# A change to a kernel

A Trainium2 kernel in raw Bass. Each change is traced through the code before it is run; then its result is given, and at the end why.

## The inputs

From the reference program:

~~~python
D_MODEL = 1024
BATCH = 1
SEQ = 256
DEPTH = 2
HEAD_DIM = 64
N_HEADS_A = 8
N_HEADS_B = 8
N_KV_B = 2
GQA_GROUP = N_HEADS_B // N_KV_B
DILATED_BRANCHES = ((128, 1), (512, 4), (2048, 16))
SWA_WINDOW = 128
BLK = 128
ROPE_THETA = 10000.0
D_FF = 3584
N_EXPERTS = 8
TOP_K = 2
RMS_EPS = 1e-5
WIDTH_A = N_HEADS_A * HEAD_DIM
WIDTH_B = N_HEADS_B * HEAD_DIM
KV_WIDTH_B = N_KV_B * HEAD_DIM
MIX_WIDTH = WIDTH_A + WIDTH_B
IN_SIZES = (WIDTH_A, WIDTH_A, WIDTH_A, WIDTH_B, KV_WIDTH_B, KV_WIDTH_B)
IN_WIDTH = sum(IN_SIZES)
IN_SPLITS = tuple(int(c) for c in np.cumsum(IN_SIZES)[:-1])
N_DENSE = (DEPTH + 1) // 2
N_MOE = DEPTH // 2
DEPTH_2 = 1
CTX_LEN = 256
GRID_W = 64
N_HEADS = 8
D_ATTN = N_HEADS * 2 * HEAD_DIM
D_HYENA = D_MODEL
SHORT_CONV = 3
FILTER_EMB = 33
FILTER_ORDER = 64
DECAY_TARGET = 1e-2
FAST_DECAY_PCT = 0.3
SLOW_DECAY_PCT = 1.5
D_FF_2 = 2816
Q_BLOCK = 128
N_MOD = 9
N_PROJ = 3 * D_HYENA + 3 * D_ATTN + 2 * D_MODEL
EPS = 1e-6
_drawn_inputs = setup_inputs
def setup_inputs(seed=0):
    out = dict(first_inputs(seed))
    for name, value in second_inputs(seed + 1).items():
        if name != "x":
            out[name + "_2"] = value
    return out
def setup_inputs(seed=0):
    import zlib
    import numpy as np
    out = dict(_drawn_inputs(seed))
    spreads = {}
    factors = {'mix_norm_a': 3.757,
     'mix_norm_b': 3.913,
     'sinks': 4.783,
     'ffn_norm': 3.191,
     'final_norm': 2.795,
     'b_ada_2': 3.733,
     'norm_g_2': 4.8,
     'hy_conv_b_2': 36.881,
     'filt_b1_2': 4.479,
     'filt_b2_2': 4.377,
     'filt_b3_2': 3.135,
     'filt_freq_2': 8.0,
     'lambda_k1_2': 24.632,
     'subln_g_2': 64.0,
     'lambda_q2_2': 3.835,
     'lambda_k2_2': 6.613}
    for name, (base, spread) in spreads.items():
        noise = np.random.default_rng([zlib.crc32(name.encode()), seed]).standard_normal(out[name].shape)
        drawn = base * np.exp(spread * noise) if base else spread * noise
        out[name] = jnp.asarray(drawn.astype(out[name].dtype))
    for name, factor in factors.items():
        out[name] = (out[name] * factor).astype(out[name].dtype)
    return out
~~~

## The kernel

This version passes the check below. Parts that the changes do not touch are left out, as marked.

~~~python
import math
from contextlib import ExitStack
import numpy as np
import concourse.bass as bass
from concourse import mybir
F32 = mybir.dt.float32
F32R = mybir.dt.float32r
I32 = mybir.dt.int32
U32 = mybir.dt.uint32
ALU = mybir.AluOpType
ACT = mybir.ActivationFunctionType
X = mybir.AxisListType.X
# ... lines 13 to 16 left out
TILES = SEQ // P
# ... lines 18 to 21 left out
NE = 8
# ... lines 23 to 38 left out
def shape_constants():
# ... lines 40 to 59 left out
    parts["iota"] = np.broadcast_to(np.arange(P), (P, P))
    parts["before"] = np.triu(np.ones((P, P)), 1)
    parts["row"] = np.arange(P)[:, None] + P * np.arange(2 * TILES)[None, :]
    first = {k: v for k, v in parts.items()}
# ... lines 64 to 74 left out
    tt = t[:, None]
# ... lines 76 to 111 left out
    return pack(first) + pack(parts)
def build(nc, t, out, AT1, N1, AT2, N2):
    ctx = ExitStack()
    with ctx:
        def sb(name, shape, dt=F32):
            return ctx.enter_context(nc.sbuf_tensor(name, shape, dt))
        def sem(name):
            return ctx.enter_context(nc.semaphore(name))
# ... lines 120 to 156 left out
        small = sb("small", [P, 512])
        idx8 = sb("idx8", [P, TILES, 8], U32)
        gates = sb("gates", [P, NE, TILES])
# ... lines 160 to 212 left out
        chosen = ar(2816, TILES, NE)
# ... lines 214 to 252 left out
            c = 2 * (i % 4)
            return kT2[:, c:c + 2, SEQ:2 * SEQ] if i < 4 else qT2[:, c:c + 2, :] if i < 8 else kT2[:, c:c + 2, 0:SEQ]
        ps = ctx.enter_context(nc.psum_tensor("ps", [P, 8, 512], F32))
        def k1(name):
            o, n = AT1[name]
            return c1[:, o:o + n]
        def k2(name):
            o, n = AT2[name]
            return c2[:, o:o + n]
        ident = k1("ident")
        ones = k1("ones")
        ident_in, consts_in, vecs_in, ctx_in, rows_in, pos_in = (sem(n) for n in ("ident_in", "consts_in", "vecs_in", "ctx_in", "rows_in", "pos_in"))
        x_in = [sem(f"x_in{tt}") for tt in range(TILES)]
        c2_in, w4_in, filt_in, rope2_in = (sem(n) for n in ("c2_in", "w4_in", "filt_in", "rope2_in"))
        A_full = [[sem(f"A_full{s}{h}") for h in range(2)] for s in range(2)]
        B_full = [sem(f"B_full{s}") for s in range(2)]
        A_lo_free = sem("A_lo_free")
        tile_done = sem("tile_done")
        vt_done, vt_copied, c_silu = sem("vt_done"), sem("vt_copied"), sem("c_silu")
        row_copied, spread, spread_copied, gain_in, pool_step, mods_ready = (sem(n) for n in ("row_copied", "spread", "spread_copied", "gain_in", "pool_step", "mods_ready"))
        act_step, dve_step = sem("act_step"), sem("dve_step")
        ang_ready, table_ready = sem("ang_ready"), sem("table_ready")
        x_ready, x_tile, eps_ready = sem("x_ready"), sem("x_tile"), sem("eps_ready")
        pn_std, pn_xn, pn_tp, pn_hi, pn_lo = (sem(n) for n in ("pn_std", "pn_xn", "pn_tp", "pn_hi", "pn_lo"))
        nrm_std, nrm_xn, nt_tp, nt_act, nt_dve = (sem(n) for n in ("nrm_std", "nrm_xn", "nt_tp", "nt_act", "nt_dve"))
        pj_act, pj_dve = sem("pj_act"), sem("pj_dve")
        silu_done, h_ready, tp_done, hdT_ready, down_done, acc_free = (sem(n) for n in ("silu_done", "h_ready", "tp_done", "hdT_ready", "down_done", "acc_free"))
        A_high, A_split = sem("A_high"), sem("A_split")
# ... lines 281 to 287 stand in the diff
        rt_done, rt_ready, rt_exp = sem("rt_done"), sem("rt_ready"), sem("rt_exp")
        slot_mm, most_ready, col_ready, sel_ready = (sem(n) for n in ("slot_mm", "most_ready", "col_ready", "sel_ready"))
        cleared, placed, put, rows_back = (sem(n) for n in ("cleared", "placed", "put", "rows_back"))
        gathered, xg_ready, named, unnamed, gcol_kept, scattered = (sem(n) for n in ("gathered", "xg_ready", "named", "unnamed", "gcol_kept", "scattered"))
        results_in = [sem(f"results_in{c}") for c in range(2)]
        f_mm, f_arg, f_sin, f_dec, f_h = (sem(n) for n in ("f_mm", "f_arg", "f_sin", "f_dec", "f_h"))
        k_mm, k_copied, rn_mm, rn_read = sem("k_mm"), sem("k_copied"), sem("rn_mm"), sem("rn_read")
        z_used, ut_tp, ut_copied, u_mm, y_ready, i_mm, i_used = (sem(n) for n in ("z_used", "ut_tp", "ut_copied", "u_mm", "y_ready", "i_mm", "i_used"))
        lam_ready, sl_sq, sl_std = sem("lam_ready"), sem("sl_sq"), sem("sl_std")
        s2_mm, s2_max, s2_exp, s2_p, s2_tp, s2_pt, s2_pv, s2_o = (sem(n) for n in ("s2_mm", "s2_max", "s2_exp", "s2_p", "s2_tp", "s2_pt", "s2_pv", "s2_o"))
        gates_open = sem("gates_open")
        y_mixed = sem("y_mixed")
        xh_high, xh_low, z_first, i_lin, u_high, u_split = (sem(n) for n in ("xh_high", "xh_low", "z_first", "i_lin", "u_high", "u_split"))
        o_scaled, ot_tp, ot_hi, ot_lo = (sem(n) for n in ("o_scaled", "ot_tp", "ot_hi", "ot_lo"))
        wo_std, x_mixed, pn_plain, fin_std, x_out, gated, acc_half, squared = (sem(n) for n in ("wo_std", "x_mixed", "pn_plain", "fin_std", "x_out", "gated", "acc_half", "squared"))
        out_done = sem("out_done")
        a, b, s, f, ja, jd, q, xc = 0, 0, 0, 0, 0, 0, 0, 0
        ph = {}
        A_LANDED, TILES_THROUGH, landed, through = [], [], [[0, 0], [0, 0]], 0
        SPLIT = {}
        def take(nb, loads, tiles):
            nonlocal a, through
            for _ in range(nb):
                landed[a % 2][0] += 16 * loads
                A_LANDED.append(landed[a % 2][0])
                through += tiles
                TILES_THROUGH.append(through)
                a += 1
# ... lines 316 to 390 left out
        def pairs(eng, nb, first=0, straight=False):
            lo, hi = first // 2, nb // 2
# ... lines 393 to 414 left out
        def unit_landed(p, e, i, u):
            if isinstance(e, int) and isinstance(i, int):
                return A_LANDED[p["a"] + e * p["nb"] + 2 * i + u]
            return e * (8 * p["nb"]) + i * 16 + A_LANDED[p["a"] + u]
        def ffn_count(p, T, e, i, u, tt, back=0):
            return e * (2 * p["nb"]) + i * 4 + (2 * u + (tt + 1) * (2 // T) - 2 * back + p["s"])
        def thru(p, T, e, i, u, tt, back=0):
            return ffn_count(p, T, e, i, u, tt, back) + (p["td"] - p["s"])
        def started(v):
            return not isinstance(v, int) or v > 0
# ... lines 425 to 431 left out
        class Chain:
            def __init__(self, eng, sm):
                self.eng, self.sm, self.n = eng, sm, 0
            def done(self, ins):
                ins.then_inc(self.sm, 1)
                self.n += 1
                self.eng.wait_ge(self.sm, self.n)
        block = ctx.enter_context(nc.Block())
        @block.sync
        def _(sp):
# ... lines 442 to 449 left out
            def load_A(a, n, w, width=BW, first=0):
                v = w2d(w)
                for h in range(2):
# ... lines 453 to 455 left out
                    sp.dma_start(ringA[:, a % 2, sl, 0:width], v[:, sl, bass.ds(n * BW + first, width)]).then_inc(A_full[a % 2][h], 16)
            def load_proj(p, w, first=0):
                for n in range(p["nb"]):
                    load_A(p["a"] + n, n, w, first=first)
# ... lines 460 to 462 left out
            def load_ffn(p, wg, wu, wd, e=0, ring=None, also=None):
                nb = p["nb"]
                vd = wd.rearrange("(k p) n -> p k n", p=P)
                def A(n, i, u):
                    a0 = p["a"] + u
                    for h in range(2):
                        if isinstance(i, int) and i == 0 and a0 - 2 not in SPLIT:
                            half_free(a0, h)
                        else:
                            sp.wait_ge(A_split, e * (2 * nb) + i * 4 + (2 * (p["q"] + u) - 3 + h))
                        sl = slice(4 * h, 4 * h + 4)
                        sp.dma_start(ringA[:, a0 % 2, sl, 0:FB], w2d(wg)[:, sl, bass.ds(n * FB, FB)]).then_inc(A_full[a0 % 2][h], 16)
                        sp.dma_start(ringA[:, a0 % 2, sl, FB:BW], w2d(wu)[:, sl, bass.ds(n * FB, FB)]).then_inc(A_full[a0 % 2][h], 16)
                def B(n, i, u):
                    b0 = p["b"] + u
                    v = e * nb + i * 2 + (b0 - 1)
                    if started(v):
                        sp.wait_ge(B_low, v)
                    sp.dma_start(ringB[:, b0 % 2, :, :], vd[:, bass.ds(n * 2, 2), :]).then_inc(B_full[b0 % 2], 16)
# ... lines 482 to 487 left out
                B(0, 0, 0)
                A(2, 1, 0)
                B(1, 0, 1)
                A(3, 1, 1)
                B(2, 1, 0)
                with sp.Fori(2, nb // 2) as i:
                    A(i * 2, i, 0)
                    B(i * 2 - 1, i - 1, 1)
                    A(i * 2 + 1, i, 1)
                    B(i * 2, i, 0)
                m = nb // 2
                if nb % 2:
                    A(nb - 1, m, 0)
                    B(nb - 2, m - 1, 1)
                    B(nb - 1, m, 0)
                else:
                    B(nb - 1, m - 1, 1)
            def load_experts(p, wg, wu, wd):
                nb = p["nb"]
                def A(e, i, u):
                    a0 = p["a"] + u
                    for h in range(2):
                        if isinstance(e, int) and e == 0 and isinstance(i, int) and i == 0:
                            half_free(a0, h)
                        else:
                            sp.wait_ge(A_split, e * (2 * nb) + i * 4 + (2 * (p["q"] + u) - 3 + h))
                        sl = slice(4 * h, 4 * h + 4)
                        sp.dma_start(ringA[:, a0 % 2, sl, :], w2d((wg, wu)[u](e))[:, sl, bass.ds(i * BW, BW)]).then_inc(A_full[a0 % 2][h], 16)
                def B(e, i, u):
                    n, b0 = i * 2 + u, p["b"] + u
                    v = e * nb + i * 2 + (b0 - 1)
# ... lines 519 to 525 stand in the diff
                            B(e, i - 1, u)
                def rows_of_next(e):
# ... lines 528 to 534 stand in the diff
                    pairs_of(e, 4, nb // 2)
                def start(e):
# ... lines 537 to 542 stand in the diff
                with sp.Fori(1, NE - 1) as e:
                    start(e)
                    rest(e)
                start(NE - 1)
                pairs_of(NE - 1, 1, nb // 2)
                B(NE - 1, nb // 2 - 1, 0)
                return lambda: B(NE - 1, nb // 2 - 1, 1)
            rows = [("attn_norm", 16), ("ffn_norm", 16), ("mix_norm_a", 8), ("mix_norm_b", 8), ("norm_g_2", 48),
                    ("c_2", 8), ("c_ctx_2", 8), ("hy_bias_2", 8)]
            at = 0
            for tt in range(TILES):
                sp.dma_start(x[:, tt, :], t["x"][tt * P:(tt + 1) * P, :]).then_inc(x_in[tt], 16)
            sp.dma_start(c1[:, 0:P], t["const1"][:, 0:P]).then_inc(ident_in, 16)
            for n, r in rows:
                sp.dma_start(vst[at:at + r, 0, :], t[n].rearrange("(r q) -> r q", q=P)).then_inc(vecs_in, 16)
                at += r
            sp.dma_start(vst[0:72, 1, :], t["hy_conv_w_2"].rearrange("(r q) -> r q", q=P)).then_inc(vecs_in, 16)
            sp.dma_start(vst[72:96, 1, :], t["hy_conv_b_2"].rearrange("(r q) -> r q", q=P)).then_inc(vecs_in, 16)
            sp.dma_start(vst[0:72, 2, :], t["b_ada_2"].rearrange("(r q) -> r q", q=P)).then_inc(vecs_in, 16)
            load_A(ph["in0"]["a"], 0, t["w_in"][0:D, :])
            sp.dma_start(c1[:, P:N1], t["const1"][:, P:N1]).then_inc(consts_in, 16)
            sp.dma_start(posi[:, :], t["positions"].rearrange("(t p) -> p t", p=P), allow_slow_non_contiguous=True).then_inc(pos_in, 16)
            for l in range(2):
                wi = t["w_in"][l * D:(l + 1) * D, :]
                p = ph[f"in{l}"]
                for n in range(5):
                    if l or n:
                        load_A(p["a"] + n, n, wi, FB if n == 4 else BW)
# ... lines 571 to 586 left out
            kvc = lambda n: load_A(ph["kvc"]["a"] + n, n % 2, t["w_in_2"], first=(5 if n < 2 else 4) * D)
# ... lines 588 to 622 left out
        def _(pe):
# ... lines 624 to 676 left out
            def project(p, lhs, bank=lambda u, tt: 4 + 2 * u + tt, last_cols=BW, between=None):
# ... lines 678 to 681 left out
                for n, i, u in pairs(pe, nb, straight=not p["ja"]):
                    a0 = p["a"] + u
                    cols = last_cols if nb % 2 and isinstance(n, int) and n == nb - 1 else BW
                    for tt in range(T):
                        if not (isinstance(n, int) and n < 2):
# ... lines 687 to 696 left out
            def feed(p, lhs, T, e=0, ready=None, xsm=None, after=None, head=1, leads=True, drains=True, rows=None, turns_free=None, halves=False):
# ... lines 698 to 714 left out
                def gu(i, u, h):
                    early = rows and isinstance(i, int) and i == 0 and u == 1 and h == 0
                    a_ = e * (2 * nb) + i * 4 + (2 * (p["q"] + u) + h + 1)
                    for tt in range(T):
# ... lines 719 to 723 left out
                        if tt == 0:
                            pe.wait_ge(A_split, a_)
                            if isinstance(i, int) and i == 0 and u == 0:
# ... lines 727 to 755 left out
                def down(i, u, tts=range(T), weights=None):
                    first = isinstance(i, int) and i == 0 and u == 0
                    for tt in tts:
                        buf = tt if T == 2 else u
                        if first and tt == 0 and (p["f"] or not isinstance(e, int)):
# ... lines 761 to 764 left out
                        for q in range(2):
                            for n, (l, r) in enumerate(((0, 0), (0, 1), (1, 0))):
                                for half in range(2):
                                    w = Bs[:, q, r, :] if weights is None else weights[r][:, q, :]
                                    m = mm(ps[:, 4 + 2 * tt + half, :], hds[:, buf, l, q, :], w[:, half * 512:(half + 1) * 512],
                                           start=first and q == 0 and n == 0, stop=q == 1 and n == 2, skip_group_check=True)
                        m.then_inc(down_done, 2 // T)
                def body(i, u, last):
                    lead = leads and isinstance(i, int) and i == 0 and u == 0
# ... lines 774 to 778 left out
                    if turns_free and isinstance(i, int):
# ... lines 780 to 790 left out
                    if after and isinstance(i, int):
# ... lines 792 to 794 left out
            def gate_or_up(e, i, u, h, T, lhs, ready, rows_split_):
                for tt in range(T):
# ... lines 797 to 803 left out
                    if tt == 0:
                        pe.wait_ge(A_split, e * (2 * NB1) + i * 4 + (2 * (moe["q"] + u) + h + 1))
                        if isinstance(i, int) and i == 0 and u == 0:
# ... lines 807 to 832 left out
            def down_part(e, i, u, T, weights=None, qs=range(2)):
                first = isinstance(i, int) and i == 0 and u == 0
                for tt in range(T):
                    if first and tt == 0:
# ... lines 837 to 840 left out
                    for q in qs:
                        for n, (l, r) in enumerate(((0, 0), (0, 1), (1, 0))):
                            for half in range(2):
                                m = mm(ps[:, 4 + 2 * tt + half, :], hds[:, u if T == 1 else tt, l, q, :], (Bs[:, q, r, :] if weights is None else weights[r][:, q, :])[:, half * 512:(half + 1) * 512],
                                       start=first and q == 0 and n == 0, stop=q == 1 and n == 2, skip_group_check=True)
# ... lines 846 to 872 left out
            def expert(e):
                first, final = isinstance(e, int) and e == 0, isinstance(e, int) and e == NE - 1
# ... lines 875 to 877 left out
                def body(i, u, last):
                    lead = first and isinstance(i, int) and i == 0
# ... lines 880 to 892 left out
                    if isinstance(i, int):
                        after(2 * i + u)
                blocks(pe, NB1, body, 2)
            def spread_row(n, bank=1):
                m, half = n // 2, n % 2
                pe.wait_ge(row_copied, n + 1)
                if m in COL_OF:
                    if n:
                        pe.wait_ge(spread_copied, units_before(n))
                    both_rows = k1("pick").rearrange("p (w c) -> p w c", w=2)[:, :, 0]
# ... lines 903 to 905 left out
                else:
                    for q, (g, who) in enumerate(GATE_OF[m]):
                        pe.wait_ge(spread_copied, units_before(n) + q)
                        mm(ps[:, bank, :], k1("pick")[:, who * P:(who + 1) * P], arow[:, n % 2, :], start=True, stop=True).then_inc(spread, 1)
            def modulation(n, bank=1):
                if n and n < NADA - 1:
                    pe.wait_ge(spread_copied, units_before(n))
                elif n == 0:
                    pe.wait_ge(c_silu, 1)
                a0 = ADA[n][0]
                for k in range(KC):
                    if k % 4 == 0:
                        pe.wait_ge(A_full[a0 % 2][k // 4], A_LANDED[a0])
                    q = 32 * (k % 4)
                    m = mm(ps[q:q + 32, bank, :], cT[:, k, :], ringA[:, a0 % 2, k, :], start=k < 4, stop=k >= 4)
                    if k == 3:
                        m.then_inc(A_lo_free, 1)
                m.then_inc(tile_done, 1)
            def heads(l):
# ... lines 925 to 968 left out
                def mods(i):
                    if ROWS_AT[l][i] is not None:
                        modulation(ROWS_AT[l][i])
# ... lines 972 to 1015 left out
            for g in range(3):
                r = VROWS[g]
                last = tr(ps[:, 7, g * P:g * P + r], vst[0:r, g, :], ident[0:r, 0:r])
            last.then_inc(vt_done, 1)
            for l in range(2):
                def second_tile(n, tt, nm=f"attn{l}"):
                    if n == 0 and tt == 0:
                        for hf in range(2):
                            turn_rows(nm, 1, hf)
                def first_tile(n, tt, l=l):
                    if n == 1 and tt == 0 and l == 1:
                        norm(call["ff0c"])
                    if n == 1 and tt == 1:
                        for hf in range(2):
                            turn_rows(f"ffn{l}", 0, hf)
                for hf in range(2):
                    turn_rows(f"attn{l}", 0, hf)
                project_split(ph[f"in{l}"], f"attn{l}", second_tile)
                heads(l)
                project_split(ph[f"out{l}"], f"mix{l}", first_tile)
                if l == 0:
                    feed(ph["dense"], split_stream, 2, rows="ffn0")
                    idle_products(2)
            def logits(tt):
                pe.wait_ge(pn_hi, PN["ffn1"]["hi"] + tt + 1)
                pe.wait_ge(pn_lo, PN["ffn1"]["lo"] + tt + 1)
                for k in range(KC):
                    last = mm(ps[:, tt, 0:NE], stream(tt, k), rout[:, k, :], start=k == 0, stop=k == KC - 1)
# ... lines 1044 to 1055 stand in the diff
            mm(ps[:, 0, c0 + NE:c0 + 2 * NE], ones, chosen[:, 0, :], start=False, stop=True)
            for tt in range(TILES):
                last = mm(ps[:, 0, c0 + 2 * NE:c0 + 3 * NE], ones, chosen[:, tt, :], start=tt == 0, stop=tt == TILES - 1)
            last.then_inc(slot_mm, 1)
            spread_row(16, 5)
            spread_row(17, 4)
            pe.wait_ge(most_ready, 2)
            with pe.If(pe.value_load(most[0:1, 0:1], min_val=0, max_val=SEQ) < CAP + 1):
                gather_first()
                expert(0)
                with pe.Fori(1, NE - 1) as e:
                    expert(e)
                expert(NE - 1)
            with pe.Else():
                with pe.Fori(0, NE - 1) as e:
                    all_tokens(e)
                all_tokens(NE - 1)
            def x_rows(n):
                if n in (2, 3):
                    for hf in range(2):
                        turn_rows("ff0x", n - 2, hf)
            def x_rows_out(n):
                if n in (3, 4):
                    pe.wait_ge(pn_hi, PN["ff0x"]["hi"] + n - 2)
                    pe.wait_ge(pn_lo, PN["ff0x"]["lo"] + n - 2)
            feed(ph["ff0c"], lambda l, tt, k: split_c[l][:, k, tt * P:(tt + 1) * P], 2, ready=2 * ph["ff0c"]["xc"] + 1, xsm=xs_split, head=3, drains=False, after=x_rows, turns_free=x_rows_out)
            feed(ph["ff0x"], lambda l, tt, k: split_x[l][:, k, tt * P:(tt + 1) * P], 2, ready=2 * ph["ff0x"]["xc"] + 1, xsm=xs_split, leads=False)
            def context_tile(q):
# ... lines 1084 to 1204 left out
            def project_late(p, first, lhs):
                for n in range(p["nb"]):
                    G = first + n
# ... lines 1208 to 1321 left out
        def _(pool):
            G = nc.gpsimd
            ch = Chain(pool, pool_step)
# ... lines 1325 to 1333 left out
            ch.done(G.tensor_scalar(slot_of[:, :, 0], k1("row")[:, 0:1].broadcast_to([P, NE + 1]), float(2 * SKIP), None, ALU.add))
# ... lines 1335 to 1345 left out
            pool.sem_inc(mods_ready, 1)
# ... lines 1347 to 1365 left out
            for w, (gain, bias, rows_, fac) in enumerate(((1, 2, (0, 1), 0.5), (3, 5, (2,), 1.0), (5, 8, (3,), 0.5))):
# ... lines 1367 to 1376 left out
                pool.sem_inc(mods_ready, 1)
        @block.scalar
        def _(act):
            A = nc.scalar.activation
            ch = Chain(act, act_step)
# ... lines 1382 to 1389 left out
            def norm(c, wait, src, scale, bias=None, dst=None, nparts=1, eps=1e-5, parts=False):
                for sm, v in wait:
# ... lines 1392 to 1394 left out
            def stats(c, wait, src, nparts=1, eps=1e-5):
                for sm, v in wait:
# ... lines 1397 to 1410 left out
            def tile_stats(nm, tt, src, wait, cols=None, j=None):
                for sm, v in wait:
# ... lines 1413 to 1436 left out
            def copy_out(p, dst, func=ACT.Copy, last_cols=BW, bank=lambda u, tt: 4 + 2 * u + tt, straight=True):
                nb, T = p["nb"], p["tiles"]
                for n, i, u in pairs(act, nb, straight=straight):
                    cols = last_cols if nb % 2 and isinstance(n, int) and n == nb - 1 else BW
# ... lines 1441 to 1443 left out
            def A_parts(p, e, i, u, h, fresh=False):
                act.wait_ge(A_full[(p["a"] + u) % 2][h], e * (16 * p["nb"]) + i * 32 + A_LANDED[p["a"] + u])
                if fresh:
# ... lines 1447 to 1460 left out
            def feed(p, T, e=0, ahead=False, head=1, leads=True, drains=True, before=None, within=None, split_rows=None, early=False):
# ... lines 1462 to 1469 left out
                def body(i, u, last):
                    if before and isinstance(i, int):
                        before(2 * i + u)
                    if not (leads and isinstance(i, int) and i == 0 and u == 0):
                        hidden(*((i, 0) if u else (i - 1, 1)))
                    if within and isinstance(i, int):
                        within(2 * i + u)
                    nxt = (i + 1, 0) if u else (i, 1)
                    lead = early and isinstance(i, int) and i == 0 and u == 0
# ... lines 1479 to 1518 left out
            def modulation(n, bank=1):
                act.wait_ge(tile_done, ADA[n][1])
                if n >= 2:
                    act.wait_ge(spread, units_before(n - 1))
                A(arow[:, n % 2, :], ps[:, bank, :], ACT.Copy).then_inc(row_copied, 1)
# ... lines 1524 to 1588 left out
            def expert(e):
                first, final = isinstance(e, int) and e == 0, isinstance(e, int) and e == NE - 1
                def before(n):
# ... lines 1592 to 1595 left out
                    if n == 2 and not first:
                        keep_y(e - 1)
                def body(i, u, last):
                    if isinstance(i, int):
                        before(2 * i + u)
                    lead = first and isinstance(i, int) and i == 0
# ... lines 1602 to 1641 left out
            for l in range(2):
# ... lines 1643 to 1691 left out
                def mods(i):
                    if ROWS_AT[l][i] is not None:
                        modulation(ROWS_AT[l][i])
# ... lines 1695 to 1745 left out
                if l == 0:
                    A_parts(nxt, 0, 0, 0, 0, fresh=True)
                tile_stats(ffn, 0, x, [(pj_dve, p["jd"] + 3)])
                tile_root(0, 1, D)
                if l == 0:
                    A_parts(nxt, 0, 0, 0, 1, fresh=True)
# ... lines 1752 to 1761 left out
            modulation(16, 5)
            act.wait_ge(rt_exp, 1)
            A(small[:, 306:308], small[:, 304:306], ACT.Exp).then_inc(rt_exp, 1)
            nc.scalar.preload_act_table(ACT.Silu)
            modulation(17, 4)
            A_parts(ph["moe"], 0, 0, 0, 0, fresh=True)
            spread_row(16, 5)
            spread_row(17, 4)
            A_parts(ph["moe"], 0, 0, 0, 1, fresh=True)
# ... lines 1771 to 1974 left out
            A_parts(ph["ff1"], 0, 0, 0, 0, fresh=True)
# ... lines 1976 to 1981 left out
            A_parts(ph["ff1"], 0, 0, 0, 1, fresh=True)
# ... lines 1983 to 1998 left out
        def _(dve):
            V = nc.vector
            ch = Chain(dve, dve_step)
            def wait(*pairs_):
                for sm, v in pairs_:
                    dve.wait_ge(sm, v)
# ... lines 2005 to 2007 left out
            def scaled(name, src, nparts=1):
                n = D // nparts
                dve.wait_ge(nrm_std, SQ[name])
                ch.done(V.reciprocal(rr[:, 0:2 * nparts], std[:, 0:2 * nparts]))
# ... lines 2012 to 2028 left out
            def tile_scale(nm, tt, src, nth, sl=slice(0, D), j=None):
# ... lines 2030 to 2032 left out
                ch.done(V.reciprocal(rr[:, j:j + 1], std[:, j:j + 1]))
# ... lines 2034 to 2079 left out
            def feed(p, T, e=0, ahead=False, head=1, leads=True, drains=True, after=None, within=None, split_rows=None, settles=True, early=False):
# ... lines 2081 to 2087 left out
                def body(i, u, last):
                    if not (leads and isinstance(i, int) and i == 0 and u == 0):
                        hidden(*((i, 0) if u else (i - 1, 1)))
                    if within and isinstance(i, int):
                        within(2 * i + u)
                    nxt = (i + 1, 0) if u else (i, 1)
                    if early and isinstance(i, int) and i == 0 and u == 0:
# ... lines 2095 to 2120 left out
                    if after and isinstance(i, int):
# ... lines 2122 to 2153 left out
            def first_selection():
# ... lines 2155 to 2157 left out
                for tt in range(TILES):
                    last = V.tensor_scalar(sel[:, tt, :], k1("iota"), pcol[:, tt:tt + 1], None, ALU.is_equal)
                last.then_inc(sel_ready, 1)
            def places():
                at, hit, to = small[:, 400:416].rearrange("p (t e) -> p t e", t=TILES), small[:, 416:448].rearrange("p (j e) -> p j e", j=2 * TILES), small[:, 448:452]
                for tt in range(TILES):
                    last = V.scalar_tensor_tensor(at[:, tt, :], k1("iota")[:, 0:NE], float(P), slots[:, :, tt], ALU.mult, ALU.add)
                last.then_inc(placed, 1)
                dve.wait_ge(placed, 1)
                for j in range(2 * TILES):
                    last = V.scalar_tensor_tensor(hit[:, j, :], k1("iota")[:, 0:NE], ixf[:, j % 2, j // 2:j // 2 + 1], at[:, j % 2, :], ALU.is_equal, ALU.mult)
                last.then_inc(placed, 1)
                dve.wait_ge(placed, 2)
                V.tensor_reduce(to, hit, X, ALU.add).then_inc(placed, 1)
                dve.wait_ge(placed, 3)
                V.tensor_copy(place[:, :], to).then_inc(placed, 1)
                V.tensor_copy(mine[:, :, 1].bitcast(F32), small[:, 310:314])
                V.tensor_scalar(small[:, 452:453], small[:, 344:345], float(CAP), float(SKIP), ALU.is_gt, ALU.mult).then_inc(placed, 1)
                dve.wait_ge(placed, 5)
                V.tensor_scalar(mine[:, :, 0], k1("row"), small[:, 452:453], None, ALU.add).then_inc(placed, 1)
            def dispatch(e):
                for half in range(2):
                    dve.wait_ge(gathered, 2 * e + (half + 1))
                    g = vcol[:, 0, 24 + 4 * half:28 + 4 * half].unsqueeze(2).broadcast_to([P, 4, P])
                    V.tensor_tensor(xgT[:, 4 * half:4 * half + 4, :], ps[:, 6 + half, :].rearrange("p (k s) -> p k s", k=4), g, ALU.mult).then_inc(xg_ready, 1)
            def rows_part(e, h):
                dve.wait_ge(xg_high, 2 * e + (h + 1))
                V.tensor_tensor(xgs[:, 1, 4 * h:4 * h + 4, :], xgT[:, 4 * h:4 * h + 4, :], f32(xgs[:, 0, 4 * h:4 * h + 4, :]), ALU.subtract).then_inc(xg_split, 1)
            def expert(e):
                first, final = isinstance(e, int) and e == 0, isinstance(e, int) and e == NE - 1
                def after(n):
# ... lines 2189 to 2194 stand in the diff
                def body(i, u, last):
                    lead = first and isinstance(i, int) and i == 0
                    nxt = (i + 1, 0) if u else (i, 1)
                    if not u and not lead:
                        pair_low(e, i - 1)
                    if last and final:
                        gate_times_up(e, i, 1)
                        down_low(e, i, 0, down_home(ph["moe"], ph["moe"]["b"]))
                        part_low(e, i, 0, 1)
                        down_low(e, i, 1, last_home)
                        part_low(e, i, 1, 1, 3)
                        unit_low(e, *nxt, 0)
                        unit_low(e, *nxt, 1)
                        return
                    unit_low(e, *nxt, 0)
                    if last and not final:
                        rows_part(e + 1, 0)
                    if u:
                        gate_times_up(e, i, 1)
                    unit_low(e, *nxt, 1)
                    if last and not final:
                        rows_part(e + 1, 1)
                    if u:
                        down_low(e, i, 0)
                    elif not lead:
                        down_low(e, i - 1, 1)
                    if isinstance(i, int):
                        after(2 * i + u)
# ... lines 2223 to 2228 left out
            def post(name, src, g, stream, signal):
                dve.wait_ge(nrm_std, SQ[name])
                dve.wait_ge(mods_ready, 4)
                ch.done(V.reciprocal(rr[:, 0:2], std[:, 0:2]))
# ... lines 2233 to 2246 left out
            def vectors_out():
                wait((vt_done, 1))
# ... lines 2249 to 2252 left out
            def rope_angles():
                wait((pos_in, 16), (consts_in, 16))
                ch.done(V.tensor_copy(posf[:, :], posi[:, :]))
                ang = small[:, 0:128].rearrange("p (t f) -> p t f", t=TILES)
                for tt in range(TILES):
                    ch.done(V.tensor_scalar(small[:, 128:160], k1("inv"), posf[:, tt:tt + 1], None, ALU.mult))
# ... lines 2259 to 2261 left out
                dve.sem_inc(ang_ready, 1)
# ... lines 2263 to 2279 left out
            for l in range(2):
# ... lines 2281 to 2308 left out
                for n in range(5):
# ... lines 2310 to 2312 left out
                    if l == 0 and n == 1:
                        wait((table_ready, 2))
                    if n in (1, 2):
                        wait((pj_act, p["ja"] + 2), (pj_dve, p["jd"] + 2))
                        rope_heads(n - 1, 0, 8)
                        if n == 2:
                            dve.sem_inc(rope_ready, 1)
                    if n == 3:
                        wait((pj_act, p["ja"] + 4), (pj_dve, p["jd"] + 4))
                        for tt in range(TILES):
                            rope_heads(tt, 1536, 4)
                        dve.sem_inc(rope_ready, 1)
# ... lines 2325 to 2331 left out
                rep = lambda m: k1(m).unsqueeze(1).broadcast_to([P, 4, 384])
# ... lines 2333 to 2346 left out
                def weights(g):
# ... lines 2348 to 2351 left out
                    ch.done(V.reciprocal(small[:, 160 + o:168 + o], small[:, 152 + o:160 + o]))
# ... lines 2353 to 2364 left out
                wait((pj_act, p["ja"] + 5), (pj_dve, p["jd"] + 5))
                for tt in range(TILES):
                    rope_heads(tt, 2048, 1, dup=True)
                dve.sem_inc(rope_ready, 1)
# ... lines 2369 to 2407 left out
                        A_parts(nxt, 0, 0, 0, h)
                if l == 0:
                    rows_low(ffn, 0, 0, gain)
                if l == 1:
                    rows_low(ffn, 0, 1, gain)
                add_out(p, 1, 1)
                if l == 0:
                    rows_low(ffn, 0, 1, gain)
                tile_scale(ffn, 1, x, 2)
                for hf in range(l, 2):
                    rows_low(ffn, 1, hf, gain)
                dve.wait_ge(pj_dve, p["jd"] + 4)
                dve.sem_inc(x_ready, 1)
                if l == 0:
                    feed(ph["dense"], 2, settles=False, early=True)
                    def settle(tt):
                        dve.wait_ge(down_done, ph["dense"]["s"] + 2 * NB1 - 1 + tt)
                        V.tensor_tensor(x[:, tt, :], x[:, tt, :], acc(tt), ALU.add).then_inc(x_tile, 1)
                        if tt == 1:
                            dve.wait_ge(x_tile, 2)
                            dve.sem_inc(acc_free, 1)
                            dve.sem_inc(x_ready, 1)
            lg = small[:, 256:272].rearrange("p (t e) -> p t e", t=TILES)
            top = small[:, 272:288].rearrange("p (t e) -> p t e", t=TILES)
            ixf = small[:, 288:304].rearrange("p (t e) -> p t e", t=TILES)
            for tt in range(TILES):
                wait((rt_done, tt + 1))
                ch.done(V.tensor_copy(lg[:, tt, :], ps[:, tt, 0:NE]))
# ... lines 2436 to 2453 stand in the diff
                ch.done(V.scalar_tensor_tensor(slots[:, :, tt], ps[:, 0, c0 + tt * NE:c0 + (tt + 1) * NE], 1.0, chosen[:, tt, :], ALU.add, ALU.mult))
            ch.done(V.tensor_scalar(slots[:, :, :], slots[:, :, :], 1.0, None, ALU.subtract))
            V.tensor_reduce(small[:, 344:345], ps[:, 0, c0 + 2 * NE:c0 + 3 * NE], X, ALU.max).then_inc(most_ready, 1)
            dve.wait_ge(most_ready, 1)
            V.tensor_copy(most[:, :], small[:, 344:345]).then_inc(most_ready, 1)
            dve.wait_ge(most_ready, 2)
            p = ph["moe"]
            gcol = small[:, 340:342]
            with dve.If(dve.value_load(most[0:1, 0:1], min_val=0, max_val=SEQ) < CAP + 1):
                first_selection()
                unit_low(0, 0, 0, 0)
                dispatch(0)
                for h in range(2):
                    rows_part(0, h)
                unit_low(0, 0, 0, 1)
                expert(0)
                with dve.Fori(1, NE - 1) as e:
# ... lines 2471 to 2476 stand in the diff
                        nxt = (i + 1, 0) if u else (i, 1)
                        if u:
                            gate_times_up(e, i, 2)
                        for h in range(2):
                            unit_low(e, *nxt, h)
                        if u == 0:
                            down_low(e, i, 0)
                        else:
                            part_low(e, i, 0, 2)
                            down_low(e, i, 1)
                            part_low(e, i, 1, 2)
                    blocks(dve, NB1, body)
                    dve.wait_ge(down_done, e * (2 * NB1) + (p["s"] + 2 * NB1))
                    dve.wait_ge(acc_free, e + 1)
                    V.tensor_copy(gcol, gates[:, bass.ds(e, 1), :].rearrange("p o t -> p (o t)")).then_inc(gcol_ready, 1)
                    dve.wait_ge(gcol_ready, e + 1)
                    for tt in range(TILES):
                        last = V.scalar_tensor_tensor(x[:, tt, :], acc(tt), gcol[:, tt:tt + 1], x[:, tt, :], ALU.mult, ALU.add)
                    last.then_inc(acc_free, 1)
                for h in range(2):
                    unit_low(0, 0, 0, h)
                x_parts(hT, 0, xr_high, xr_split)
                with dve.Fori(0, NE - 1) as e:
                    all_tokens(e)
                all_tokens(NE - 1)
                dve.wait_ge(acc_free, 1 + NE)
                for h in range(2):
                    context_low(h)
            def x_rows(n):
# ... lines 2506 to 2512 left out
                if n == 1:
                    dve.wait_ge(nrm_std, SQ["final"])
                    ch.done(V.reciprocal(rr[:, 0:2], std[:, 0:2]))
# ... lines 2516 to 2546 left out
            wait((c2_in, 16), (filt_in, 16 * 7))
            fa, fk, fr = flt[0:64, 512:768], flt[0:64, 768:1024], decay[0:64, 0:256]
            for j in range(3):
# ... lines 2550 to 2552 left out
                dve.sem_inc(f_arg, 1)
            nf = k2("notfirst")
            for tt in range(TILES):
                wait((f_mm, 4 + tt), (f_dec, tt + 1))
# ... lines 2557 to 2569 left out
            wait((f_h, 3))
            V.scalar_tensor_tensor(hd[:, 1, :], hd[:, 1, :], -1.0, hd[:, 1, :], ALU.mult, ALU.max)
            ch.done(V.scalar_tensor_tensor(hs[:, 1, :], hs[:, 1, :], -1.0, hs[:, 1, :], ALU.mult, ALU.max))
            for h in range(2):
                wait((xh_high, h + 1))
                V.tensor_tensor(hTR[:, 4 * h:4 * h + 4, :], hT[:, 4 * h:4 * h + 4, :], f32(hcTR[:, 4 * h:4 * h + 4, :]), ALU.subtract).then_inc(xh_low, 1)
            for q in range(1, 10, 2):
                wait((k_mm, q + 1), (k_copied, q))
# ... lines 2578 to 2584 left out
            wait((rn_mm, 1))
            rn = small[:, 460:468]
            ch.done(V.tensor_scalar(rn, ps[:, 3, 0:KC], 1e-6, None, ALU.add))
            ch.done(V.reciprocal(rn, rn))
            dve.sem_inc(rn_read, 1)
# ... lines 2590 to 2622 left out
            def filtered_low(c):
                wait((u_high, c + 1))
                V.tensor_tensor(split_u[1][:, c, :], uT[:, c, :], f32(split_u[0][:, c, :]), ALU.subtract).then_inc(u_split, 1)
            for c in range(KC):
                wait((i_lin, c + 1), (i_mm, c + 1))
# ... lines 2628 to 2635 left out
            def rotate_late(v, tt):
                ch.done(rotate(v[:, tt, :], v[:, tt, :], 16, 2, cos2[:, tt, :], sin2[:, tt, :]))
                if tt:
                    dve.sem_inc(rope_ready, 1)
            def lambda_sums():
                wait((rope2_in, 16 * 6))
# ... lines 2642 to 2646 left out
                dve.sem_inc(lam_ready, 1)
            for nm, n in LATE[6:14]:
# ... lines 2649 to 2655 left out
                if nm == "q2" and n == 1:
                    lambda_sums()
                    wait((pj_act, ph["kv2"]["ja"]), (pj_dve, ph["kv2"]["jd"]))
# ... lines 2659 to 2661 left out
                if nm == "kv2" and n in (1, 2):
                    if n == 1:
                        wait((pj_act, p["ja"] + 2), (pj_dve, p["jd"] + 2))
# ... lines 2665 to 2669 left out
            wait((lam_ready, 2))
# ... lines 2671 to 2684 left out
            for n in range(16):
# ... lines 2686 to 2688 left out
                ch.done(V.reciprocal(ri, small[:, 404 + m:406 + m]))
# ... lines 2690 to 2705 left out
            ch.done(V.reciprocal(small[:, 416:432], small[:, 432:448]))
# ... lines 2707 to 2727 left out
            wait((gates_open, 2))
            ch.done(V.tensor_tensor(YH[:, :, :], YH[:, :, :], SGh, ALU.mult))
            weight_low(ph["dao"], 1, 0)
            wait((gates_open, 4))
# ... lines 2732 to 2748 left out
            def mixed_add(tt):
                dve.wait_ge(wo_std, tt + 1)
                ch.done(V.reciprocal(rr[:, 2 + tt:3 + tt], std[:, tt:tt + 1]))
# ... lines 2752 to 2765 left out
            wait((mods_ready, 4))
# ... lines 2767 to 2780 left out
            for tt in range(TILES):
# ... lines 2782 to 2786 left out
                ch.done(V.reciprocal(rr[:, tt:tt + 1], std[:, tt:tt + 1]))
# ... lines 2788 to 2813 left out
~~~

## The check

Each version is built for the chip and then run in the instruction-level simulator with its race detector on. The run must end, and the outputs must be finite and agree with the reference within bounds. A version can fail by a data race, a semaphore race, a deadlock, NaN or inf, wrong values, a read of memory that it has not written, or a refusal by the build. The simulator fills memory that was never written with NaN and refuses most reads of bytes that still belong to an earlier tile. The race detector takes semaphore waits and drains, with what follows from them, as order. Queue order serves between TensorE's matmuls and transposes, except in the row-tile case below; on another engine it does not order a compute instruction's write after an earlier compute instruction's read, whatever the distance. It also counts as data races, when nothing orders them, two engines on one PSUM bank and 32-partition quadrant, reads included; two matmuls from different row tiles of one tiling mode into one bank and quadrant; and two Pool instructions in which different Q7 cores both read or both write the same 16 partitions, the cores being counted from each operand's start partition. A wait on an engine's compute instruction covers its earlier compute instructions. Most reads of SBUF or PSUM bytes last written under another tensor's name are refused, padding included.

## Change 1, to the kernel above

~~~diff
--- before.py
+++ after.py
@@ -281,7 +281,7 @@
         B_high, B_low = sem("B_high"), sem("B_low")
         hd_high = sem("hd_high")
         xs_high, xs_split, xr_high, xr_split, xg_high, xg_split = (sem(n) for n in ("xs_high", "xs_split", "xr_high", "xr_split", "xg_high", "xg_split"))
-        gcol_ready = sem("gcol_ready")
+        gcol_ready, gate_step = sem("gcol_ready"), sem("gate_step")
         rope_ready, qt_tp, qt_act, qt_dve = (sem(n) for n in ("rope_ready", "qt_tp", "qt_act", "qt_dve"))
         sc_done, nm_ready, e_ready, p_ready = (sem(n) for n in ("sc_done", "nm_ready", "e_ready", "p_ready"))
         pt_done, pt_act, pt_dve, pv_done, o_done = (sem(n) for n in ("pt_done", "pt_act", "pt_dve", "pv_done", "o_done"))
@@ -519,7 +519,11 @@
                     if started(v):
                         sp.wait_ge(B_low, v)
                     sp.dma_start(ringB[:, b0 % 2, :, :], wd(e).rearrange("(k p) n -> p k n", p=P)[:, bass.ds(n * 2, 2), :]).then_inc(B_full[b0 % 2], 16)
-                def pairs_of(e, first, last):
+                def pairs_of(e, first, last, fresh=False):
+                    if fresh:
+                        for u in range(2):
+                            A(e, first, u)
+                        first += 1
                     with sp.Fori(first, last) as i:
                         for u in range(2):
                             A(e, i, u)
@@ -528,7 +532,7 @@
                     sp.wait_ge(tile_done, e * (2 * nb) + (p["td"] + 2))
                     sp.dma_start(xrow, taken[bass.ds(e * P + P, P), :]).then_inc(rows_back, 16)
                 def rest(e):
-                    pairs_of(e, 1, 4)
+                    pairs_of(e, 1, 4, isinstance(e, int) and e == 0)
                     if isinstance(e, int) and e == 0:
                         sp.wait_ge(put, 16 * 2 * TILES)
                     rows_of_next(e)
@@ -537,6 +541,8 @@
                     for u in range(2):
                         A(e, 0, u)
                         B(e - 1, nb // 2 - 1, u)
+                for u in range(2):
+                    B(0, 0, u)
                 for u in range(2):
                     A(0, 0, u)
                 rest(0)
@@ -1044,12 +1050,12 @@
                 last.then_inc(rt_done, 1)
             pe.wait_ge(rows_in, 16 * 3)
             logits(0)
+            modulation(16, 5)
             for hf in range(2):
                 turn_rows("ffn1", 1, hf)
-            modulation(16, 5)
             logits(1)
             modulation(17, 4)
-            pe.wait_ge(rt_ready, 1)
+            pe.wait_ge(rt_ready, 2)
             before, c0 = k1("before"), 2 * NE
             mm(ps[:, 0, c0:c0 + NE], before, chosen[:, 0, :], start=True, stop=True)
             mm(ps[:, 0, c0 + NE:c0 + 2 * NE], before, chosen[:, 1, :], start=True, stop=False)
@@ -2189,6 +2195,7 @@
                     if n in (0, 1) and final:
                         context_low(n)
                     if n == 3 and first:
+                        gate_values(Chain(dve, gate_step))
                         places()
                     if n == NB1 - 2 and not final:
                         dispatch(e + 1)
@@ -2436,18 +2443,20 @@
                 ch.done(V.max(top[:, tt, :], lg[:, tt, :]))
                 ch.done(V.max_index(idx8[:, tt, :], top[:, tt, :], lg[:, tt, :]))
                 ch.done(V.tensor_copy(ixf[:, tt, :], idx8[:, tt, :]))
+                ch.done(V.tensor_scalar(chosen[:, tt, :], k1("iota")[:, 0:NE], ixf[:, tt, 0:1], None, ALU.is_equal))
+                V.scalar_tensor_tensor(chosen[:, tt, :], k1("iota")[:, 0:NE], ixf[:, tt, 1:2], chosen[:, tt, :], ALU.is_equal, ALU.add).then_inc(rt_ready, 1)
+            dve.wait_ge(rt_ready, 2)
             V.tensor_tensor(small[:, 304:306], top[:, :, 1], top[:, :, 0], ALU.subtract).then_inc(rt_exp, 1)
-            wait((rt_exp, 2))
-            ch.done(V.tensor_scalar(small[:, 308:310], small[:, 306:308], 1.0, None, ALU.add))
-            ch.done(V.reciprocal(small[:, 310:312], small[:, 308:310]))
-            ch.done(V.tensor_tensor(small[:, 312:314], small[:, 306:308], small[:, 310:312], ALU.mult))
-            for tt in range(TILES):
-                V.tensor_scalar(small[:, 320:328], k1("iota")[:, 0:NE], ixf[:, tt, 0:1], small[:, 310 + tt:311 + tt], ALU.is_equal, ALU.mult)
-                ch.done(V.tensor_scalar(small[:, 328:336], k1("iota")[:, 0:NE], ixf[:, tt, 1:2], small[:, 312 + tt:313 + tt], ALU.is_equal, ALU.mult))
-                ch.done(V.tensor_tensor(gates[:, :, tt], small[:, 320:328], small[:, 328:336], ALU.add))
-                ch.done(V.tensor_scalar(chosen[:, tt, :], k1("iota")[:, 0:NE], ixf[:, tt, 0:1], None, ALU.is_equal))
-                ch.done(V.scalar_tensor_tensor(chosen[:, tt, :], k1("iota")[:, 0:NE], ixf[:, tt, 1:2], chosen[:, tt, :], ALU.is_equal, ALU.add))
-            dve.sem_inc(rt_ready, 1)
+            def gate_values(ch):
+                wait((rt_exp, 2))
+                ch.done(V.tensor_scalar(small[:, 308:310], small[:, 306:308], 1.0, None, ALU.add))
+                ch.done(V.reciprocal(small[:, 310:312], small[:, 308:310]))
+                ch.done(V.tensor_tensor(small[:, 312:314], small[:, 306:308], small[:, 310:312], ALU.mult))
+            def gates_by_expert(ch):
+                for tt in range(TILES):
+                    V.tensor_scalar(small[:, 320:328], k1("iota")[:, 0:NE], ixf[:, tt, 0:1], small[:, 310 + tt:311 + tt], ALU.is_equal, ALU.mult)
+                    ch.done(V.tensor_scalar(small[:, 328:336], k1("iota")[:, 0:NE], ixf[:, tt, 1:2], small[:, 312 + tt:313 + tt], ALU.is_equal, ALU.mult))
+                    ch.done(V.tensor_tensor(gates[:, :, tt], small[:, 320:328], small[:, 328:336], ALU.add))
             dve.wait_ge(slot_mm, 1)
             c0 = 2 * NE
             for tt in range(TILES):
@@ -2471,6 +2480,9 @@
                     expert(e)
                 expert(NE - 1)
             with dve.Else():
+                gates_chain = Chain(dve, gate_step)
+                gate_values(gates_chain)
+                gates_by_expert(gates_chain)
                 places()
                 def all_tokens(e):
                     def body(i, u, last):
~~~

### Trace

1. Hunks in order.
- Semaphores: adds `gate_step`.
- `pairs_of` (sync): a `fresh` form issues `A(e, first, 0)` and `A(e, first, 1)` and then starts the loop one later. Touches ringA, `A_full`, `A_split`.
- `rest`: `fresh` is true only for integer e = 0.
- Start of `load_experts`: `B(0, 0, 0)` and `B(0, 0, 1)` move ahead of `A(0, 0, u)`. Touches ringB, `B_full`, `B_low`.
- TensorE: `modulation(16, 5)` (bank 5) moves ahead of `turn_rows("ffn1", 1, hf)`, and the wait on `rt_ready` becomes 2.
- VectorE `after(3)`: `gate_values` with a new Chain, before `places()`.
- VectorE router: `chosen` is built in the first tile loop, `rt_ready` rises once per tile, and the gate arithmetic becomes two functions.
- VectorE Else: gate values and per-expert gates run before `places()`.

2. `gate_step`. Is there room? The printed names add up to roughly 150 semaphores, and the Trainium skill's overview gives the 256 on the core, of which some are reserved. One more is taken to fit. Its only users are the two Chains.

3. Sync loads, with nb = 3584/256 = 14.
- Old order: A00 A01, then i=1: A10 B00 A11 B01; i=2: A20 B10 A21 B11; i=3: likewise.
- New order: B00 B01, A00 A01, A10 A11, then `Fori(2, 4)`: A20 B10 A21 B11, A30 B20 A31 B21.
- The sequence of A and the sequence of B are each unchanged. No block is doubled or dropped: the loop at i=2 loads B(0,1,u), and `pairs_of(e, 4, 7)` starts at B(0,3,u).

4. Waits of these loads. A(0,1,u) waits for `A_split` at 4 + 2(q+u) - 3 + h = 2(q+u) + 1 + h. That is the half h of unit q+u, whose slot it replaces, and TensorE waits for the same number for that unit. It now stands behind both B(0,0,0) and B(0,0,1), so their waits matter to it. B(0,0,0) waits `B_low >= b-1` and B(0,0,1) waits `B_low >= b`, so all dense blocks are split before the second slot is overwritten. These are the numbers used before.

5. Can early B loads hang the queue? `B_low` up to b comes from the dense feed in layer 0, which needs nothing of the experts. Sync has already issued the dense loads. The waits are therefore met without A(0,0,u). Each ringB slot has its own `B_full`, so the two DMAs do not share a counter.

6. Could ringB serve something else in layer 1? The arena lines are left out. The printed uses of ringB are the B loads alone. The dense feed's `B(1, 0, 1)` has v = 0 and no wait, so the printed code already loads this buffer unguarded around an output projection. Nothing printed contradicts the move.

7. `modulation(16, 5)` on TensorE. Bank 5 held the layer-1 output projection, n = 0, tt = 1 (`4 + 2 * u + tt`). Formerly `turn_rows("ffn1", 1)` stood between. Has VectorE read bank 5 yet? ACT's `tile_stats(ffn, 0, ...)` waits `pj_dve` at jd+3, and jd+4 is the full count after `add_out(p, 1, 1)`. The first three additions therefore include (0,1). For l = 1, `rows_low(ffn, 0, 1, gain)` precedes `add_out(p, 1, 1)`, whose bank is 7. `logits(0)` waits `pn_lo` for tile 0, signalled by VectorE after those three. A wait on an engine's compute instruction covers its earlier compute instructions, so bank 5 is free.

8. Does the late addition collide? It reads bank 7 while TensorE writes 0 and 5. `turn_rows("ffn1", 0, hf)` runs within the output projection, which fills banks 4 to 7, so the banks of these rows likely lie elsewhere. Its exact lines are left out.

9. Can the swap deadlock? `modulation(16)` needs `spread_copied` at units_before(16) and `A_full` of its slot. No `spread_row(15)` is printed between `heads(1)` and this point on TensorE, so row 15 belongs to the heads phase, ahead of tile 1. The ADA load waits on ring slots released by the projection. Neither needs tile 1's transposes. ACT reaches its own `modulation(16, 5)` later and reads after `tile_done`, while `turn_rows` goes on. The order of `tile_done` increments is kept, 16 before 17.

10. Router loop. Trip tt=0: `rt_done` 1, copy, max, index, `ixf`, then `chosen[:, 0, :]` by a chained compare and an in-place add that increments `rt_ready` to 1. Trip tt=1 touches the other columns and makes 2. The unchained add reads `ixf` and `chosen`, both completed through `ch.done`. TensorE's wait of 2 covers both tiles and VectorE's copies out of banks 0 and 1, so `start=True` on bank 0 is safe.

11. `chosen` is arena memory and is now written before `rt_exp` reaches 2. Does an earlier reader of those bytes lose its order? VectorE enters this loop after `rows_low(ffn, 1, 1, gain)`, which uses tile 1's transposes. Those follow ACT's tile-1 statistics and TensorE's reads of the normalised rows. The bytes around `ar(2816, ...)` are left out, but this chain covers the natural readers.

12. `small[:, 304:306]` is written after `rt_ready` 2 from chained `top`, and increments `rt_exp` to 1. ACT waits 1, runs Exp into 306:308 and makes 2. VectorE goes on to `slot_mm`, which does not need Exp.
- The removed wait also ordered ACT's older work. `unit_low` needs ACT's A parts, which ACT issues after Exp.
- `dispatch(0)` needs TensorE's gather, which stands after `spread_row(16, 5)` and `spread_row(17, 4)` with `row_copied` 17 and 18. That includes ACT's `modulation(17, 4)`, later than Exp.

13. `gate_values` in the If branch. `after(3)` with `first` is traced once, i=1, u=1. The chain waits `gate_step` 1, 2, 3. Its `wait((rt_exp, 2))` depends on an ACT instruction before the branch, so no cycle. Columns 308:314 are written before `places` copies 310:314 into `mine`; printed code overwrites none of 304:314 in between (`places` uses 400:453, the maximum 344). Operands are [P, 2] fp32 in SBUF, legal as before.

14. Is `gates` still read in the If branch, where it is now never written? The only printed reader is `gcol` in `all_tokens`, in Else. `gather_first` and `keep_y` are left out. The printed If path carries weights through `mine` and the `named` and `gcol_kept` semaphores, so no fault is shown.

15. Else branch. A new Chain starts at 0 in the exclusive branch: 1 to 3 for the values, then 4 to 7 for two tiles. The unchained write of 320:328 is covered by the next instruction's wait, and the second tile overwrites 320:336 only after the addition completed. `gates` is complete before `all_tokens(0)`.

16. Weighing. Every printed wait closes. The riskiest access is bank 5 under the earlier `modulation(16, 5)`, closed by `logits(0)` waiting on `pn_lo`, whose signal follows three additions. Remaining doubt lies in left-out aliases of ringB and `chosen`, and in unseen readers of `gates`. A pass is expected.

Verdict before the run: it passes the check (chance of passing: 82 in 100).

### Result

The version passed the check. It also gave the right result on a Trainium2 chip.

## Why change 1 passed

A near version deadlocked:

~~~text
DeadlockException: Deadlock detected!
simulate(): machine quiescent with 12 timeline(s) still parked — deadlock:
  Core 0: DVE waits for an instruction of its own.
  The program has branches, so an instruction said to be still to come may never run.
  Core 0: DVE is stuck at I-14755 (EventSemaphore, just before kernel.py:2514): dve_step (Sem130) is 113 and must be >= 120. DVE I-14774 (Reciprocal, kernel.py:2520) would add 1, but comes 11 instructions after this wait, on the same engine; 170 more instructions would add to it.
[cut]
~~~

From that version to this one (the hunks that bear on the fault; 3 others are left out):

~~~diff
--- before.py
+++ after.py
@@ -282,5 +282,5 @@
         hd_high = sem("hd_high")
         xs_high, xs_split, xr_high, xr_split, xg_high, xg_split = (sem(n) for n in ("xs_high", "xs_split", "xr_high", "xr_split", "xg_high", "xg_split"))
-        gcol_ready = sem("gcol_ready")
+        gcol_ready, gate_step = sem("gcol_ready"), sem("gate_step")
         rope_ready, qt_tp, qt_act, qt_dve = (sem(n) for n in ("rope_ready", "qt_tp", "qt_act", "qt_dve"))
         sc_done, nm_ready, e_ready, p_ready = (sem(n) for n in ("sc_done", "nm_ready", "e_ready", "p_ready"))
@@ -2190,5 +2196,5 @@
                         context_low(n)
                     if n == 3 and first:
-                        gate_values()
+                        gate_values(Chain(dve, gate_step))
                         places()
                     if n == NB1 - 2 and not final:
@@ -2442,10 +2448,10 @@
             dve.wait_ge(rt_ready, 2)
             V.tensor_tensor(small[:, 304:306], top[:, :, 1], top[:, :, 0], ALU.subtract).then_inc(rt_exp, 1)
-            def gate_values():
+            def gate_values(ch):
                 wait((rt_exp, 2))
                 ch.done(V.tensor_scalar(small[:, 308:310], small[:, 306:308], 1.0, None, ALU.add))
                 ch.done(V.reciprocal(small[:, 310:312], small[:, 308:310]))
                 ch.done(V.tensor_tensor(small[:, 312:314], small[:, 306:308], small[:, 310:312], ALU.mult))
-            def gates_by_expert():
+            def gates_by_expert(ch):
                 for tt in range(TILES):
                     V.tensor_scalar(small[:, 320:328], k1("iota")[:, 0:NE], ixf[:, tt, 0:1], small[:, 310 + tt:311 + tt], ALU.is_equal, ALU.mult)
@@ -2475,6 +2481,7 @@
                 expert(NE - 1)
             with dve.Else():
-                gate_values()
-                gates_by_expert()
+                gates_chain = Chain(dve, gate_step)
+                gate_values(gates_chain)
+                gates_by_expert(gates_chain)
                 places()
                 def all_tokens(e):
~~~

The weak place is the gate arithmetic, which this change traces in both arms of `dve.If` / `dve.Else`. `Chain.done` raises `self.n` in Python while the code is traced, in both arms, but a run executes only one arm's `then_inc`. A chain that spans the branch and is used later would wait for increments from the arm not taken.

The near version did this with the outer `ch` on `dve_step`. Its message says `dve_step` is 113 and must be >= 120, a shortfall of 7. The Else arm's calls account for exactly 7: three `ch.done` in `gate_values` plus two for each of two tiles in `gates_by_expert`. So the If arm likely ran, its 3 increments landed, and the next `ch.done` after the branch waited for 7 that never come.

This version passes `Chain(dve, gate_step)` in the If arm and `gates_chain` in the Else arm. Each starts at n = 0 on a semaphore not yet raised, so the waits are 1 to 3 or 1 to 7. No printed line waits on `gate_step` after the branch, and `dve_step` stays level with `ch.n`. The rule comes from the code's `Chain`; the message confirms it. The version was also right on a Trainium2 chip.

The trace in hindsight. Step 15 decided it: "A new Chain starts at 0 in the exclusive branch", with the counts 1 to 3 and 4 to 7, together with step 2's "Its only users are the two Chains". The trace did not say what a shared `dve_step` chain would do after the branch, and it ranked bank 5 as the riskiest place instead. Steps 6, 8, 11 and 14 rested on left-out lines (other uses of ringB, the banks of `turn_rows`, the bytes around `chosen`, unseen readers of `gates`), and step 9 inferred where row 15 is spread. The pass shows no fault from these in the arm that the run took. Which arm the passing run took is not printed; the arm not taken was not run.

To carry over. When chained instructions are moved into the arms of a runtime branch, check whether the build-time counter is also used after the branch: equal additions in both arms are not enough while the counter sums the two. Two cures serve: the counter restarts from its value before the branch for the second arm, with both arms adding equally, or each arm uses its own chain on a semaphore that is not waited on later.
